# A change to a kernel

A Trainium2 kernel in Tile. Each change is traced through the code before it is run; then its result is given, and at the end why.

## The inputs

From the reference program:

~~~python
D_MODEL = 2048
BATCH = 1
SEQ = 512
DEPTH = 1
CHUNK = 64
QBLOCK = 128
FOX_HEADS = 16
FOX_HEAD_DIM = 64
FOX_WIDTH = FOX_HEADS * FOX_HEAD_DIM
MLA_HEADS = 8
MLA_NOPE_DIM = 128
MLA_ROPE_DIM = 64
MLA_V_DIM = 128
MLA_Q_LORA = 512
MLA_KV_LORA = 256
MLA_QK_DIM = MLA_NOPE_DIM + MLA_ROPE_DIM
MLA_WIDTH = MLA_HEADS * MLA_V_DIM
ROPE_THETA = 10000.0
D_FF = 4 * D_MODEL
LN_EPS = 1e-5
RMS_EPS = 1e-6
N_ADA = 6
IN_SPLITS = (3 * FOX_WIDTH, FOX_HEADS, MLA_Q_LORA, MLA_KV_LORA, MLA_ROPE_DIM, D_MODEL, D_MODEL)
D_IN = sum(IN_SPLITS)
kernel_name = 'hybrid_fox_mla_sqrelu_block'
_drawn_inputs = setup_inputs
def setup_inputs(seed: int = 0) -> dict:
    key = jax.random.key(seed)
    ks = jax.random.split(key, 24)
    beta = (8.0 * DEPTH) ** -0.25
    f32 = jnp.float32
    def nrm(k, shape, fan_in, mult=1.0):
        return jax.random.normal(k, shape, f32) * (fan_in ** -0.5) * mult
    def gain(k, shape):
        return 1.0 + 0.02 * jax.random.normal(k, shape, f32)
    def bias(k, shape):
        return 0.02 * jax.random.normal(k, shape, f32)
    return {
        'x': jax.random.normal(ks[0], (BATCH, SEQ, D_MODEL), f32),
        'c': jax.random.normal(ks[1], (BATCH, D_MODEL), f32),
        'w_ada': nrm(ks[2], (DEPTH, D_MODEL, N_ADA * D_MODEL), D_MODEL),
        'b_ada': bias(ks[3], (DEPTH, N_ADA * D_MODEL)),
        'w_in': nrm(ks[4], (DEPTH, D_MODEL, D_IN), D_MODEL),
        'b_forget': jax.random.uniform(ks[5], (DEPTH, FOX_HEADS), f32, minval=1.0, maxval=5.0),
        'g_q_norm': gain(ks[6], (DEPTH, MLA_Q_LORA)),
        'w_q_up': nrm(ks[7], (DEPTH, MLA_Q_LORA, MLA_HEADS * MLA_QK_DIM), MLA_Q_LORA),
        'g_kv_norm': gain(ks[8], (DEPTH, MLA_KV_LORA)),
        'w_kv_up': nrm(ks[9], (DEPTH, MLA_KV_LORA, MLA_HEADS * (MLA_NOPE_DIM + MLA_V_DIM)), MLA_KV_LORA),
        'w_branch_fox': nrm(ks[10], (DEPTH, FOX_WIDTH, D_MODEL), FOX_WIDTH),
        'w_branch_mla': nrm(ks[11], (DEPTH, MLA_WIDTH, D_MODEL), MLA_WIDTH),
        'w_out': nrm(ks[12], (DEPTH, D_MODEL, D_MODEL), D_MODEL, beta),
        'ln1_g': gain(ks[13], (DEPTH, D_MODEL)),
        'ln1_b': bias(ks[14], (DEPTH, D_MODEL)),
        'w_mlp_up': nrm(ks[15], (DEPTH, D_MODEL, D_FF), D_MODEL),
        'w_mlp_down': nrm(ks[16], (DEPTH, D_FF, D_MODEL), D_FF, beta),
        'ln2_g': gain(ks[17], (DEPTH, D_MODEL)),
        'ln2_b': bias(ks[18], (DEPTH, D_MODEL)),
    }
def setup_inputs(seed=0):
    import zlib
    import numpy as np
    out = dict(_drawn_inputs(seed))
    spreads = {}
    factors = {'g_q_norm': 8.0,
     'w_q_up': 3.512,
     'g_kv_norm': 8.0,
     'ln1_g': 2.758,
     'ln1_b': 2.81,
     'ln2_g': 2.83,
     'ln2_b': 2.843}
    for name, (base, spread) in spreads.items():
        noise = np.random.default_rng([zlib.crc32(name.encode()), seed]).standard_normal(out[name].shape)
        drawn = base * np.exp(spread * noise) if base else spread * noise
        out[name] = __import__('jax').numpy.asarray(drawn.astype(out[name].dtype))
    for name, factor in factors.items():
        out[name] = (out[name] * factor).astype(out[name].dtype)
    return out
~~~

## The kernel

This version passes the check below. Parts that the changes do not touch are left out, as marked.

~~~python
import math
from contextlib import ExitStack
import numpy as np
import concourse.bass as bass
import concourse.tile as tile
from concourse import mybir
from concourse._compat import with_exitstack
F32 = mybir.dt.float32
F32R = mybir.dt.float32r
BF16 = mybir.dt.bfloat16
AF = mybir.ActivationFunctionType
ALU = mybir.AluOpType
AX = mybir.AxisListType
P = 128
S = 512
D = 2048
KT = D // P
NT = S // P
FH = 16
FW = 1024
QL = 512
KVL = 256
RD = 64
MH = 8
DFF = 4 * D
LN_EPS = 1e-5
RMS_EPS = 1e-6
ALPHA = 2.0**0.25
MLA_SCALE = 192.0**-0.5
RB = 3
HB = 4
BIG = 1.0e37
HUGE = 3.0e38
NFB = DFF // 512
OFF_V = 2048
OFF_CQ = 3088
OFF_GA = 3920
OFF_GB = 5968
CONST_F32 = 4 * P + S + S
CONST_BF = 4 * P
def host_constants():
# ... lines 42 to 55 left out
    ).astype(np.float32)
    ang = (pos[:, None] * inv_freq[None, :]).astype(np.float32)
    cos = np.cos(ang).astype(np.float32).T
    sin = np.sin(ang).astype(np.float32).T
# ... lines 60 to 62 left out
    b[:, 0:P] = np.eye(P)
    b[:, P : 2 * P] = np.where(idx[None, :] <= idx[:, None], 0.0, BIG)
    b[:, 2 * P : 3 * P] = np.where(idx[None, :] // 64 <= idx[:, None] // 64, 0.0, BIG)
    b = b[:, : 3 * P]
    return c, b.astype(mybir.dt.np(BF16))
def f(t):
    return t.bitcast(F32)
@with_exitstack
def tile_block(
# ... lines 72 to 81 left out
    g_kv_norm,
    w_kv_up,
    w_branch_fox,
    w_branch_mla,
# ... lines 86 to 95 left out
):
    nc = tc.nc
    PSUM = bass.MemoryType.PSUM
    def pool(name, bufs=1, side="left", space=None):
        st = ExitStack()
        kw = {} if space is None else {"space": space}
        if space is None:
            kw["side"] = side
        p = st.enter_context(tc.tile_pool(name=name, bufs=bufs, reuse_waits="tile", **kw))
        return p, st
    def dram(shape, name):
        return tc.dram_tile(list(shape), F32, name=name)
    gate_d = [dram([P, S], f"gate_d{i}") for i in range(2 * KT)]
    ada_d = [dram([1, 512], f"ada_d{i}") for i in range(8)]
# ... lines 110 to 115 left out
    cc = cp.tile([P, 4 * P], F32, name="cc")
    nc.sync.dma_start(cc, const_f[:, 0 : 4 * P])
    ident = cc[:, 0:P]
    tri = cc[:, P : 2 * P]
    ones = cc[:, 2 * P : 3 * P]
    rotm = cc[:, 3 * P : 4 * P]
    cb = cp.tile([P, 3 * P], BF16, name="cb")
    nc.gpsimd.dma_start(cb, const_b)
    identb = cb[:, 0:P]
    mask_fox = cb[:, P : 2 * P]
    mask_mla = cb[:, 2 * P : 3 * P]
    cols = cp.tile([P, P], F32, name="cols")
    cols2 = cp.tile([P, 8], F32, name="cols2")
    g1c, b1c = cols[:, 96:112], cols[:, 112:128]
    csil = cp.tile([P, KT], F32, name="csil")
    sh2 = cp.tile([P, KT], F32, name="sh2")
    sc2 = cp.tile([P, KT], F32, name="sc2")
    ga2 = cp.tile([P, KT], F32, name="ga2")
    ba2 = cp.tile([P, KT], F32, name="ba2")
    bfb = cp.tile([P, FH], F32, name="bfb")
    b_row = b_ada[0:1, :]
    def bank(name, tag="m", bufs=2, pl=None):
        return (pl or ps).tile([P, 512], F32, name=name, tag=tag, bufs=bufs)
    def gbanks(name, pl=None):
        return [bank(f"{name}_{j}", "g", 6, pl) for j in range(4)]
    def wload(src, nk, ncol, heads=None, out=None):
        raw = wp.tile([P, 1024], F32, name="raw", tag="raw", bufs=RB)
        rv = raw[:, : nk * ncol].rearrange("p (k c) -> p k c", k=nk)
        nc.sync.dma_start(rv, src.rearrange("(k p) c -> p k c", p=P))
        whs, wls = [], []
        for k in range(nk):
            if out is None:
                hi = wp.tile([P, 512], F32R, name="whi", tag="whi", bufs=HB)[:, :ncol]
                lo = wp.tile([P, 512], F32R, name="wlo", tag="wlo", bufs=HB)[:, :ncol]
            else:
                hi, lo = out[k]
            if heads is None:
                parts = [(rv[:, k], hi, lo)]
            else:
                nh, a, b = heads
                s4 = rv[:, k].rearrange("p (h c) -> p h c", h=nh)
                parts = []
                for o0, c0, cw in ((0, 0, a), (nh * a, a, b)):
                    d = [t[:, o0 : o0 + nh * cw].rearrange("p (h c) -> p h c", h=nh) for t in (hi, lo)]
                    parts.append((s4[:, :, c0 : c0 + cw], d[0], d[1]))
            for r_, h_, l_ in parts:
                nc.scalar.copy(h_, r_)
                nc.vector.tensor_sub(l_, r_, f(h_))
            whs.append(hi)
            wls.append(lo)
        return whs, wls
    def mm3(o, ah, al, bh, bl, start, stop):
        nc.tensor.matmul(o, ah, bh, start=start, stop=False)
        nc.tensor.matmul(o, ah, bl, start=False, stop=False)
        nc.tensor.matmul(o, al, bh, start=False, stop=stop)
    def group_fm(w, c0, ncol, acts, kts, name, done, pl=None, cols_=slice(0, S)):
        hold = {}
        def step(i):
            if i == 0:
                hold["b"] = gbanks(name, pl)
            ks = kts[i : i + 2]
            nk = len(ks)
            wh, wl = wload(w[ks[0] * P : (ks[-1] + 1) * P, c0 : c0 + ncol], nk, ncol)
            fin = i + nk == len(kts)
            todo = [(j, kk) for j in range(4) for kk in range(nk)]
            if i + nk < len(kts):
                todo.sort(key=lambda z: z[1])
            for j, kk in todo:
                ah, al = acts[ks[kk]]
                cs = slice(j * P, (j + 1) * P)
                mm3(
                    hold["b"][j][:, cols_], wh[kk][:, cs], wl[kk][:, cs], ah[:, cols_], al[:, cols_],
                    i + kk == 0, fin and kk == nk - 1,
                )
            if fin:
                done(hold["b"])
        return [lambda i=i: step(i) for i in range(0, len(kts), 2)]
    def group_tm(w, c0, ncol, acts, kts, name, done, pl=None, toks=range(NT), spread=1):
        hold = {}
        n = len(kts)
        def step(i):
# ... lines 197 to 199 left out
            ks = kts[i : i + 2]
            nk = len(ks)
            hold["w"].append((i, *wload(w[ks[0] * P : (ks[-1] + 1) * P, c0 : c0 + ncol], nk, ncol)))
            if i // 2 >= n // 2 - spread and i + 2 < n:
                return
            todo = [(b_, ic, kk) for b_ in range(len(toks)) for ic in range(len(hold["w"])) for kk in range(nk)]
            if i + 2 < n:
                todo.sort(key=lambda z: z[1:])
            for b_, ic, kk in todo:
                i0, wh, wl = hold["w"][ic]
                ah, al = acts[kts[i0 + kk] - kts[0]]
                cs = slice(toks[b_] * P, (toks[b_] + 1) * P)
                mm3(
                    hold["b"][b_][:, :ncol], ah[:, cs], al[:, cs], wh[kk], wl[kk],
                    i0 + kk == 0, i0 + kk == n - 1,
                )
            hold["w"] = []
            if i + nk == n:
                done(hold["b"])
        return [lambda i=i: step(i) for i in range(0, n, 2)]
    def merge(*lists, lo=0.0, hi=1.0):
        order = []
        for n, l in enumerate(lists):
            b0, b1 = (lo, hi) if n else (0.0, 1.0)
            order += [(b0 + (i + 0.5) / len(l) * (b1 - b0), n, i) for i in range(len(l))]
        order.sort()
        for _, n, i in order:
            lists[n][i]()
    def rstd(pl, v, n, tag):
        y = pl.tile([P, n], F32, name=f"rs_y_{tag}")
        t = pl.tile([P, n], F32, name=f"rs_t_{tag}")
        nc.scalar.activation(y, v, AF.Sqrt)
        nc.vector.reciprocal(y, y)
        nc.vector.tensor_mul(t, y, y)
        nc.vector.scalar_tensor_tensor(t, t, -0.5, v, ALU.mult, ALU.mult)
        nc.vector.scalar_tensor_tensor(y, t, 1.5, y, ALU.add, ALU.mult)
        return y
    qk_p, st_qk = pool("qk")
    qT = [qk_p.tile([P, S], F32, name=f"qT{i}") for i in range(8)]
    kT = [qk_p.tile([P, S], F32, name=f"kT{i}") for i in range(8)]
    vp, st_v = pool("v")
    v = vp.tile([P, NT, FW], F32, name="v")
    zf = vp.tile([P, NT, FH], F32, name="zf")
    up_, st_u = pool("u", side="right")
    u = [
        (up_.tile([P, S], F32R, name=f"uh{k}"), up_.tile([P, S], F32R, name=f"ul{k}"))
# ... lines 246 to 249 left out
    craw = sp.tile([P, KT], F32, name="craw")
    nc.sync.dma_start(craw, c.rearrange("b (p k) -> (b p) k", p=P))
    rows = sp.tile([P, P], F32, name="rows")
# ... lines 253 to 255 left out
    rows2 = sp.tile([8, P], F32, name="rows2")
# ... lines 257 to 264 left out
    def gemv_steps(cols_at, w, holds, pms=None):
        def step(k0, nk):
            apl = ada_pool["p"]
            rvs = []
            for c0, hold in zip(cols_at, holds):
                if k0 == 0:
                    hold.append(apl.tile([P, 512], F32, name="acc", tag="acc", bufs=3))
                raw = apl.tile([P, 1024], F32, name="araw", tag="araw", bufs=4 if apl is ap_ else 3)
# ... lines 273 to 289 left out
        nk = 1024 // w
        return [lambda k0=k0: step(k0, nk) for k0 in range(0, KT, nk)]
    def gemv_cols(acc, w, n):
        pm = bank(n)
        for j in range(w // P):
            nc.tensor.matmul(
                pm[:, j : j + 1], acc[:, j * P : (j + 1) * P], ones[:, 0:1], start=True, stop=True
            )
        return pm
# ... lines 299 to 301 left out
    def x_step(ka, nk):
        xs = sp.tile([P, NT, 2 * P], F32, name="xs", tag="xs", bufs=2)[:, :, : nk * P]
        nc.sync.dma_start(xs, xv[:, :, ka * P : (ka + nk) * P])
        for kk in range(nk):
            px = bank(f"px{ka + kk}")
            for t in range(NT):
                nc.tensor.transpose(px[:, t * P : (t + 1) * P], xs[:, t, kk * P : (kk + 1) * P], ident)
            xT[ka + kk] = sp.tile([P, S], F32, name=f"xT{ka + kk}", tag="xT", bufs=8)
            nc.scalar.copy(xT[ka + kk], px)
    def mod_steps(bi):
        ka, kb = blocks[bi]
        w = (kb - ka) * P
        nk = kb - ka
# ... lines 315 to 320 left out
        def finish():
            scb = sp.tile([P, 4], F32, name="scb", tag="scb", bufs=2)
            shb = sp.tile([P, 4], F32, name="shb", tag="shb", bufs=2)
            if pms:
                for pm, acc, ofs, dst in ((pms[0], hs[0], KT, scb), (pms[1], hh[0], 0, shb)):
                    for j in range(nk):
                        nc.tensor.matmul(
                            pm[j][:, 0:1], acc[:, j * P : (j + 1) * P], ones[:, 0:1], start=False, stop=True
                        )
                        bc = cols[:, ofs + ka + j : ofs + ka + j + 1]
                        if ofs:
                            nc.vector.scalar_tensor_tensor(
                                dst[:, j : j + 1], pm[j][:, 0:1], 1.0, bc, ALU.add, ALU.add
                            )
                        else:
                            nc.vector.tensor_add(dst[:, j : j + 1], pm[j][:, 0:1], bc)
            else:
                pm = gemv_cols(hs[0], w, f"pms{bi}")
                nc.vector.scalar_tensor_tensor(
                    scb[:, :nk], pm[:, :nk], 1.0, cols[:, KT + ka : KT + kb], ALU.add, ALU.add
                )
                pm = gemv_cols(hh[0], w, f"pmh{bi}")
                nc.vector.tensor_add(shb[:, :nk], pm[:, :nk], cols[:, ka:kb])
            for kt in range(ka, kb):
                j = kt - ka
# ... lines 346 to 348 left out
                nc.vector.tensor_sub(u[kt][1], xT[kt], f(u[kt][0]))
        return steps + [finish]
    def qk_steps(bi):
        ka, kb = blocks[bi]
        steps = []
        for g in range(4):
            def done(banks, g=g):
                scale = -0.125 if g < 2 else 1.0
                for j, dst in enumerate((qT + kT)[4 * g : 4 * g + 4]):
                    if bi == 0:
                        nc.scalar.activation(dst, banks[j], AF.Copy, scale=scale)
                    elif j % 2 == 0:
                        tmp = sp.tile([P, S], F32, name="tmp", tag="tmp", bufs=2)
                        nc.scalar.activation(tmp, banks[j], AF.Copy, scale=scale)
                        nc.gpsimd.tensor_add(dst, dst, tmp)
                    else:
                        nc.vector.scalar_tensor_tensor(dst, banks[j], scale, dst, ALU.mult, ALU.add)
            steps += group_fm(w_in[0], g * 512, 512, u, list(range(ka, kb)), f"qk{bi}_{g}", done)
        return steps
    all_k = list(range(KT))
    v_upto = (0, 1)
    def v_steps(ka, kb):
        steps = []
        for g, (c0, cw) in enumerate(((0, 348), (348, 346), (694, 346))):
            def v_done(banks, g=g, c0=c0, cw=cw):
                c1 = min(c0 + cw, FW)
                for t in range(NT):
                    if ka == 0:
                        nc.scalar.copy(v[:, t, c0:c1], banks[t][:, : c1 - c0])
                    else:
                        nc.vector.tensor_add(v[:, t, c0:c1], banks[t][:, : c1 - c0], v[:, t, c0:c1])
                    if g == 2:
                        nc.vector.tensor_add(
                            zf[:, t, :], banks[t][:, FW - c0 : cw], bfb if ka == 0 else zf[:, t, :]
                        )
            steps += group_tm(
                w_in[0], OFF_V + c0, cw, u[ka:kb], all_k[ka:kb], f"v{ka}_{g}", v_done
            )
        return steps
    steps = mod_steps(0)
    merge(steps[:-1])
    pc = bank("pc")
    nc.tensor.transpose(pc[:, 0:P], rows, ident)
    nc.tensor.transpose(pc[:, P : P + 6], rows2[0:6, :], ident[0:6, 0:6])
    nc.vector.tensor_copy(cols, pc[:, 0:P])
    nc.vector.tensor_copy(cols2[:, 0:6], pc[:, P : P + 6])
    steps[-1]()
    for bi in range(len(blocks)):
        if bi + 1 < len(blocks):
            merge(
                qk_steps(bi) + (v_steps(*blocks[bi]) if bi in v_upto else []),
                mod_steps(bi + 1),
                hi=0.8,
            )
        else:
            merge(qk_steps(bi))
    merge(v_steps(4, KT))
    st_s.close()
    st_a.close()
    lp, st_l = pool("lat")
    cq = [
        (lp.tile([P, S], F32R, name=f"cqh{k}"), lp.tile([P, S], F32R, name=f"cql{k}")) for k in range(4)
    ]
    ckv = [
        (lp.tile([P, S], F32R, name=f"ckh{k}"), lp.tile([P, S], F32R, name=f"ckl{k}")) for k in range(2)
    ]
    krh = lp.tile([P, S], F32R, name="krh")
    krl = lp.tile([P, S], F32R, name="krl")
    rope = lp.tile([P, 2 * S], F32, name="rope")
    nc.gpsimd.dma_start(rope, const_f[:, 4 * P :])
    cosT, sinT = rope[:, 0:S], rope[:, S : 2 * S]
    ncum = lp.tile([P, NT, FH], F32, name="ncum")
    tp, st_t = pool("lat_tmp", side="right")
    at = [tp.tile([P, 896], F32, name=f"at{t}") for t in range(NT)]
    ss = tp.tile([P, 2, NT], F32, name="ss")
    for g in range(2):
        def a_done(banks, g=g):
            for t in range(NT):
                nc.scalar.copy(at[t][:, 416 * g : 416 * (g + 1)], banks[t][:, :416])
        merge(group_tm(w_in[0], OFF_CQ + 416 * g, 416, u, all_k, f"a{g}", a_done))
    e = tp.tile([P, NT, FH], F32, name="e")
    w1 = tp.tile([P, NT, FH], F32, name="w1")
    t1 = tp.tile([P, NT, FH], F32, name="t1")
    l1 = tp.tile([P, NT, FH], F32, name="l1")
# ... lines 433 to 445 left out
    for t in range(NT):
        for j in range(t + 1):
            nc.tensor.matmul(
                pcum[:, t * FH : (t + 1) * FH], tri if j == t else ones, zf[:, j, :],
                start=(j == 0), stop=(j == t),
            )
    cum = tp.tile([P, NT, FH], F32, name="cum")
# ... lines 453 to 455 left out
    for t in range(NT):
        nc.tensor.transpose(pct[0:FH, t * P : (t + 1) * P], cum[:, t, :], ident)
    cumT = tp.tile([FH, S], F32, name="cumT")
    nc.vector.tensor_copy(cumT, pct[0:FH, :])
    nc.gpsimd.dma_start(cum_d, cumT)
    junk = tp.tile([P, 512], F32, name="junk")
    for t in range(NT):
# ... lines 463 to 473 left out
    for k in range(6):
        pt = bank(f"lt{k}")
        for t in range(NT):
            nc.tensor.transpose(pt[:, t * P : (t + 1) * P], at[t][:, k * P : (k + 1) * P], ident)
        dh, dl = cq[k] if k < 4 else ckv[k - 4]
        gcol = cols2[:, k : k + 1]
        nc.scalar.activation(dh, pt, AF.Copy, scale=gcol)
        nc.vector.scalar_tensor_tensor(dl, pt, gcol, f(dh), ALU.mult, ALU.subtract)
    def apply_rope(pl, src, pr, name):
        nc.tensor.matmul(pr, rotm, src, start=True, stop=True)
        t = pl.tile([P, S], F32, name=f"{name}_t", tag="db", bufs=2)
        nc.vector.tensor_mul(t, pr, sinT)
        nc.vector.tensor_mul(src, src, cosT)
        nc.vector.tensor_add(src, src, t)
    pkr = bank("pkr")
    for t in range(NT):
        nc.tensor.transpose(pkr[:, t * P : (t + 1) * P], at[t][:, 768:896], ident)
    kr = tp.tile([P, S], F32, name="kr")
    nc.scalar.copy(kr, pkr)
    apply_rope(tp, kr, bank("pkr2"), "kr")
    nc.scalar.copy(krh, kr)
    nc.vector.tensor_sub(krl, kr, f(krh))
    st_t.close()
    gp, st_g = pool("gates", side="right")
    ada_pool["p"], st_a = pool("ada2", side="right")
    def bg_ada(*which):
        holds = [[] for _ in which]
        def finish():
            for (vi, blk), (acc,) in zip(which, holds):
                n = f"bg{vi}_{blk}"
                if vi in (1, 2):
# ... lines 505 to 507 left out
                    if vi == 1:
                        nc.vector.tensor_add(sh2[:, k0 : k0 + 4], pm[:, 0:4], bc)
                    else:
                        nc.vector.scalar_tensor_tensor(
                            sc2[:, k0 : k0 + 4], pm[:, 0:4], 1.0, bc, ALU.add, ALU.add
                        )
                else:
                    pm = bank(n, pl=psl["p"] or ps)
                    nc.tensor.matmul(pm[0:1, :], ones[:, 0:1], acc, start=True, stop=True)
                    br = ada_pool["p"].tile([1, 512], F32, name="br", tag="br", bufs=1)
                    nc.sync.dma_start(br, b_row[:, (2 + vi) * D + blk * 512 : (2 + vi) * D + (blk + 1) * 512])
                    nc.vector.tensor_add(br, br, pm[0:1, :])
                    nc.gpsimd.dma_start(ada_d[(vi // 3) * 4 + blk], br)
        return gemv_steps([(2 + vi) * D + blk * 512 for vi, blk in which], 512, holds) + [finish]
    gate_steps, bg_steps = [], []
    for g in range(8):
        def g_done(banks, g=g):
            for j in range(4):
                sg = gp.tile([P, S], F32, name="sg", tag="sg", bufs=3)
                nc.scalar.activation(sg, banks[j], AF.Sigmoid)
                nc.gpsimd.dma_start(gate_d[4 * g + j], sg)
        gate_steps += group_fm(w_in[0], OFF_GA + 512 * g, 512, u, all_k, f"g{g}", g_done, ps)
    for vi in (1, 2, 0):
# ... lines 531 to 540 left out
    psa, st_psa = pool("psa", space=PSUM)
    fp, st_f = pool("att", side="right")
    def hilo(shape, name):
        return tuple(fp.tile(shape, F32R, name=f"{name}{n}") for n in "hl")
    qn = [hilo([P, S], f"qn{j}") for j in range(2)]
    kn = [hilo([P, S], f"kn{j}") for j in range(2)]
    vmh, vml = hilo([P, NT, 2, P], "vm")
    qrz = [hilo([P, S], f"qr{j}") for j in range(2)]
    PT_OFF = (0, 512, 896, 1152)
    PTH = [fp.tile([P, 1408], F32R, name=f"pth{i}") for i in range(2)]
    PTL = [fp.tile([P, 1408], F32R, name=f"ptl{i}") for i in range(2)]
    for i in range(2):
        nc.gpsimd.memset(f(PTH[i][:, 1152:1280]), 0.0)
        nc.gpsimd.memset(f(PTL[i][:, 1152:1280]), 0.0)
    qz = [hilo([P, S], f"qz{j}") for j in range(2)]
    for par in range(2):
        for t in qrz[par] + qz[par]:
            nc.gpsimd.memset(f(t[RD * (1 - par) : RD * (2 - par), :]), 0.0)
    PB = 4
    LAG = (1, 3, 6)
    def p_transpose(pt, i, slot, name):
        tr = bank(f"{name}_tr", tag="tr", bufs=2, pl=psa)
        for j in range(i + 1):
            nc.tensor.transpose(tr[:, j * P : (j + 1) * P], pt[:, j * P : (j + 1) * P], ident)
        for j0 in range(0, i + 1, 2):
            if j0 == i:
                sv = tr[:, j0 * P : (j0 + 1) * P]
                dh, dl = (t[slot][:, PT_OFF[j0] : PT_OFF[j0] + P] for t in (PTH, PTL))
            else:
                b0, step = ((i - 1) * P, 3 * P) if j0 == 0 else (PT_OFF[2], 2 * P)
                sv = tr[:, j0 * P : (j0 + 2) * P].rearrange("p (j q) -> p j q", j=2)
                dh, dl = (
                    t[slot][:, b0 : b0 + 2 * step].rearrange("p (j q) -> p j q", j=2)[:, :, P : 2 * P]
                    for t in (PTH, PTL)
                )
            nc.scalar.copy(dh, sv)
            nc.vector.tensor_sub(dl, sv, f(dh))
    def pv(vh, vl, slot, name):
        o = bank(f"{name}_pv", tag="pv", bufs=1, pl=psa)
        for j in range(NT):
            c0 = min(j, 2) * P
            pc_ = slice(PT_OFF[j], PT_OFF[j] + S - c0)
            mm3(o[:, c0:S], vh[:, j, :], vl[:, j, :], PTH[slot][:, pc_], PTL[slot][:, pc_], j == 0, j == NT - 1)
        return o
    def fox_prep(pr):
        kh = fp.tile([P, S], F32R, name=f"kh{pr}", tag="kh", bufs=2)
        kl = fp.tile([P, S], F32R, name=f"kl{pr}", tag="kl", bufs=2)
        nc.scalar.copy(kh, kT[pr])
        nc.vector.tensor_sub(kl, kT[pr], f(kh))
        vh = fp.tile([P, NT, P], F32R, name=f"vh{pr}", tag="vh", bufs=2)
        vl = fp.tile([P, NT, P], F32R, name=f"vl{pr}", tag="vl", bufs=2)
        vs = v[:, :, pr * P : (pr + 1) * P]
        nc.scalar.copy(vh, vs)
        nc.gpsimd.tensor_sub(vl, vs, f(vh))
        return kh, kl, vh, vl
    fox_state = {}
    def fox_units(h):
        pr, par = divmod(h, 2)
        rows_ = slice(RD * par, RD * (par + 1))
        qh, ql = qz[par]
        def prep():
            if par == 0:
                fox_state[pr] = fox_prep(pr)
            nc.scalar.copy(qh[rows_, :], qT[pr][rows_, :])
            nc.vector.tensor_sub(ql[rows_, :], qT[pr][rows_, :], f(qh[rows_, :]))
            ck = fp.tile([P, S], F32, name=f"ck{h}", tag="ck", bufs=2)
            nc.sync.dma_start(ck, cum_d[h : h + 1, :].broadcast_to([P, S]))
            fox_state["ck", h] = ck
        def scores(i):
            kh, kl, _, _ = fox_state[pr]
            ck = fox_state["ck", h]
            n = (i + 1) * P
            nn = max(n, 256)
            nm = f"f{h}_{i}"
            db = fp.tile([P, S], F32, name=f"{nm}_db", tag="db", bufs=2)
            nc.gpsimd.tensor_add(db[:, :n], ck[:, :n], ncum[:, i, h : h + 1].broadcast_to([P, n]))
            sc = bank(f"{nm}_sc", tag="sc", bufs=2, pl=psa)
            qs = slice(i * P, (i + 1) * P)
            mm3(sc[:, :nn], qh[:, qs], ql[:, qs], kh[:, :nn], kl[:, :nn], True, False)
            nc.tensor.matmul(sc[:, qs], identb, mask_fox, start=False, stop=True)
            pt = fp.tile([P, S], F32, name=f"{nm}_p", tag="p", bufs=PB)
            mx = fp.tile([P, 1], F32, name=f"{nm}_mx", tag="mx", bufs=6)
            nc.vector.tensor_tensor_reduce(
                pt[:, :n], sc[:, :n], db[:, :n], 1.0, HUGE, ALU.add, ALU.min, accum_out=mx
            )
            return pt, mx, pt[:, :n]
        def tail(slot):
            _, _, vh, vl = fox_state[pr]
            o = pv(vh, vl, slot, f"f{h}")
            nc.scalar.copy(qT[pr][rows_, :], o[rows_, :])
        return prep, scores, tail, f"f{h}"
    def mla_up(m):
        upb = [bank(f"qu{m}_{j}", tag="up", bufs=3, pl=psa) for j in range(3)]
        for k0 in (0, 2):
            wh, wl = wload(w_q_up[0][k0 * P : (k0 + 2) * P, m * 384 : (m + 1) * 384], 2, 384, (2, P, RD))
            for j in range(3):
                for kk in range(2):
                    ah, al = cq[k0 + kk]
                    cs = slice(j * P, (j + 1) * P)
                    mm3(upb[j], wh[kk][:, cs], wl[kk][:, cs], ah, al, k0 + kk == 0, k0 + kk == 3)
        for j in range(2):
            qh, ql = qn[j]
            nc.scalar.activation(qh, upb[j], AF.Copy, scale=-MLA_SCALE)
            nc.vector.scalar_tensor_tensor(ql, upb[j], -MLA_SCALE, f(qh), ALU.mult, ALU.subtract)
        qr = fp.tile([P, S], F32, name=f"qr{m}", tag="db", bufs=2)
        nc.scalar.activation(qr, upb[2], AF.Copy, scale=-MLA_SCALE)
        apply_rope(fp, qr, bank(f"qrr{m}", tag="up", bufs=3, pl=psa), f"qr{m}")
        for j in range(2):
            rows_ = slice(RD * j, RD * (j + 1))
            nc.scalar.copy(qrz[j][0][rows_, :], qr[rows_, :])
            nc.vector.tensor_sub(qrz[j][1][rows_, :], qr[rows_, :], f(qrz[j][0][rows_, :]))
        wh, wl = wload(w_kv_up[0][:, m * 512 : (m + 1) * 512], 2, 512, (2, P, P))
        for j in range(2):
            o = bank(f"ku{m}_{j}", tag="up", bufs=3, pl=psa)
            for kk in range(2):
                cs = slice(j * P, (j + 1) * P)
                mm3(o, wh[kk][:, cs], wl[kk][:, cs], ckv[kk][0], ckv[kk][1], kk == 0, kk == 1)
            kh, kl = kn[j]
            nc.scalar.copy(kh, o)
            nc.vector.tensor_sub(kl, o, f(kh))
        for t0 in range(0, NT, 2):
            o = bank(f"vu{m}_{t0}", tag="up", bufs=3, pl=psa)
            for t in (t0, t0 + 1):
                ov = o[:, (t - t0) * 256 : (t - t0 + 1) * 256]
                for kk in range(2):
                    ts_ = slice(t * P, (t + 1) * P)
                    mm3(
                        ov, ckv[kk][0][:, ts_], ckv[kk][1][:, ts_], wh[kk][:, 256:512], wl[kk][:, 256:512],
                        kk == 0, kk == 1,
                    )
            dh = vmh[:, t0 : t0 + 2].rearrange("p t h c -> p (t h c)")
            dl = vml[:, t0 : t0 + 2].rearrange("p t h c -> p (t h c)")
            nc.scalar.copy(dh, o)
            nc.vector.tensor_sub(dl, o, f(dh))
    def mla_units(h):
        m, j = divmod(h, 2)
        def prep():
            pass
        def scores(i):
            n = (i + 1) * P
            nn = max(n, 256)
            nm = f"m{h}_{i}"
            sc = bank(f"{nm}_sc", tag="sc", bufs=2, pl=psa)
            qs = slice(i * P, (i + 1) * P)
            mm3(sc[:, :nn], qn[j][0][:, qs], qn[j][1][:, qs], kn[j][0][:, :nn], kn[j][1][:, :nn], True, False)
            mm3(sc[:, :nn], qrz[j][0][:, qs], qrz[j][1][:, qs], krh[:, :nn], krl[:, :nn], False, False)
            nc.tensor.matmul(sc[:, qs], identb, mask_mla, start=False, stop=True)
            pt = fp.tile([P, S], F32, name=f"{nm}_p", tag="p", bufs=PB)
            mx = fp.tile([P, 1], F32, name=f"{nm}_mx", tag="mx", bufs=6)
            nc.vector.tensor_reduce(mx, sc[:, :n], axis=AX.X, op=ALU.min)
            return pt, mx, sc[:, :n]
        def tail(slot):
            o = pv(vmh[:, :, j, :], vml[:, :, j, :], slot, f"m{h}")
            nc.scalar.copy(kT[h], o)
        return prep, scores, tail, f"m{h}"
    order = [("up", 0)]
    for m in range(3):
# ... lines 698 to 701 left out
    step_no = 0
    def advance(force=False):
        nonlocal step_no
        step_no += 1
        while pend and (pend[0][0] <= step_no or force):
            pend.pop(0)[1]()
    def later(lag, fn):
        pend.append((step_no + lag, fn))
        pend.sort(key=lambda z: z[0])
    nh = 0
    for kind, n_ in order:
        if kind == "up":
            mla_up(n_)
            continue
        prep, scores, tail, hn = (fox_units if kind == "f" else mla_units)(n_)
        prep()
        slot = nh % 2
        nh += 1
        for i in range(NT):
            advance()
            pt, mx, src = scores(i)
            n = (i + 1) * P
            rsum = fp.tile([P, 1], F32, name=f"{hn}_{i}_rs", tag="rsum", bufs=6)
            nc.scalar.activation(pt[:, :n], src, AF.Exp, bias=mx, scale=-1.0, accum_out=rsum)
            def norm(pt=pt, rsum=rsum, n=n, nm=f"{hn}_{i}"):
                rinv = fp.tile([P, 1], F32, name=f"{nm}_ri", tag="rinv", bufs=6)
                nc.vector.reciprocal(rinv, rsum)
                nc.vector.tensor_scalar_mul(pt[:, :n], pt[:, :n], rinv)
            later(LAG[0], norm)
            later(LAG[1], lambda pt=pt, i=i, slot=slot, nm=f"{hn}_{i}": p_transpose(pt, i, slot, nm))
        later(LAG[2], lambda tail=tail, slot=slot: tail(slot))
    advance(True)
    st_f.close()
    st_psa.close()
    warm = cp.tile([P, 1], F32, name="warm")
# ... lines 737 to 742 left out
    def y_tiles(n):
        return [tuple(yp.tile([P, S], F32R, name=f"{n}{c_}{k}") for c_ in "hl") for k in range(8)]
    def y_split(dst, src):
        nc.scalar.copy(dst[0], src)
        nc.vector.tensor_sub(dst[1], src, f(dst[0]))
    yf, ym = y_tiles("yf"), y_tiles("ym")
    for k in range(8):
        y_split(yf[k], qT[k])
    y_steps = [lambda k=k: y_split(ym[k], kT[k]) for k in range(8)]
    st_qk.close()
    mp, st_m = pool("merged")
    mg = [
        (mp.tile([P, S], F32R, name=f"mgh{k}"), mp.tile([P, S], F32R, name=f"mgl{k}")) for k in range(KT)
# ... lines 756 to 761 left out
    for g in range(4):
        m1s = []
        def fox_done(banks, g=g, m1s=m1s):
            for j in range(4):
                s1 = bp.tile([P, S], F32, name="s1", tag="s1", bufs=2)
                nc.gpsimd.dma_start(s1, gate_d[4 * g + j])
                m1 = bp.tile([P, S], F32, name="m1", tag="m1", bufs=5)
                nc.vector.tensor_mul(m1, banks[j], s1)
                m1s.append(m1)
        def mla_done(banks, g=g, m1s=m1s):
            for j in range(4):
                s2 = bp.tile([P, S], F32, name="s2", tag="s2", bufs=2)
                nc.gpsimd.dma_start(s2, gate_d[KT + 4 * g + j])
                m2 = bp.tile([P, S], F32, name="m2", tag="m2", bufs=2)
                nc.vector.tensor_mul(m2, banks[j], s2)
                nc.vector.tensor_add(m2, m2, m1s[j])
                mh, ml = mg[4 * g + j]
                nc.scalar.copy(mh, m2)
                nc.vector.tensor_sub(ml, m2, f(mh))
# ... lines 781 to 789 left out
    res = [rp.tile([P, D], F32, name=f"res{t}") for t in range(NT)]
    st1 = [rp.tile([P, 4, 6], F32, name=f"st1_{t}") for t in range(NT)]
# ... lines 792 to 795 left out
    def o_done(banks, g, toks):
        op = opp["p"]
        cs = slice(g * 512, (g + 1) * 512)
        g1b = op.tile([P, 512], F32, name="g1b", tag="g1b", bufs=1)
        nc.sync.dma_start(g1b, ada_d[g].broadcast_to([P, 512]))
        for bk, t in zip(banks, toks):
            tm = op.tile([P, 512], F32, name="tm", tag="tm", bufs=2)
            nc.vector.tensor_mul(tm, bk, g1b)
            nc.vector.scalar_tensor_tensor(res[t][:, cs], res[t][:, cs], ALPHA, tm, ALU.mult, ALU.add)
            nc.vector.bn_stats(st1[t][:, g, :], res[t][:, cs])
    def out_steps(g, toks, spread=1):
        return group_tm(
            w_out[0], g * 512, 512, mg, all_k, f"o{g}_{toks[0]}", lambda b_: o_done(b_, g, toks), ps, toks, spread
        )
    def normalise(t):
        mv = rp.tile([P, 2], F32, name=f"mv1_{t}")
        nc.vector.bn_aggr(mv, st1[t])
        ve = rp.tile([P, 1], F32, name=f"ve1_{t}")
        nc.vector.tensor_scalar_add(ve, mv[:, 1:2], LN_EPS)
        y = rstd(rp, ve, 1, f"n1{t}")
        nc.vector.tensor_scalar(res[t], res[t], mv[:, 0:1], y, ALU.subtract, ALU.mult)
    def u2_steps(half):
        hs_ = slice(half * 256, half * 256 + 256)
        def step(k):
            pt = bank(f"yt{half}_{k}", pl=ps)
            for kk in (k, k + 1):
# ... lines 822 to 826 left out
                tt = opp["p"].tile([P, 256], F32, name="tt", tag="tt", bufs=3)
# ... lines 828 to 840 left out
    u2 = [
        (u2p.tile([P, S], F32R, name=f"u2h{k}"), u2p.tile([P, S], F32R, name=f"u2l{k}")) for k in range(KT)
# ... lines 843 to 849 left out
    def mlp_up(fb, half=None, hs=None):
        hs = [] if hs is None else hs
        ts_ = slice(0, S) if half is None else slice(half * 256, half * 256 + 256)
        def done(banks):
            for j in range(4):
                if len(hs) == j:
                    hs.append([hp.tile([P, S], F32R, name=n, tag=n, bufs=6) for n in ("hh", "hl")])
                hh, hl = hs[j]
                r = hp.tile([P, S], F32, name="r", tag="r", bufs=4)
                nc.scalar.activation(r[:, ts_], banks[j][:, ts_], AF.Relu)
                nc.vector.tensor_mul(r[:, ts_], r[:, ts_], banks[j][:, ts_])
                nc.scalar.copy(hh[:, ts_], r[:, ts_])
                nc.vector.tensor_sub(hl[:, ts_], r[:, ts_], f(hh[:, ts_]))
        return hs, group_fm(w_mlp_up[0], fb * 512, 512, u2, all_k, f"u{fb}_{half}", done, ps, ts_)
    prev, steps = mlp_up(0, 0)
    merge(steps, u2_steps(1), lo=0.1, hi=0.9)
    st_o.close()
    merge(mlp_up(0, 1, prev)[1])
    acc = [hp.tile([P, D], F32, name=f"macc{t}") for t in range(NT)]
    g2b = hp.tile([P, D], F32, name="g2b")
# ... lines 870 to 873 left out
            def done(banks, g=g):
                cs = slice(g * 512, (g + 1) * 512)
                for t in range(NT):
                    ac = acc[t][:, cs]
                    if fb == 0:
                        nc.vector.tensor_copy(ac, banks[t])
                    else:
                        nc.vector.tensor_add(ac, ac, banks[t])
                    if fb == NFB - 2:
                        nc.gpsimd.tensor_mul(ac, ac, g2b[:, cs])
                        nc.gpsimd.tensor_add(res[t][:, cs], res[t][:, cs], ac)
# ... lines 885 to 889 left out
    def residual(cb):
        cs = slice(cb * 512, (cb + 1) * 512)
        g1t = hp.tile([P, 512], F32, name=f"g1t{cb}", tag="r", bufs=4)
        b1t = hp.tile([P, 512], F32, name=f"b1t{cb}", tag="r", bufs=4)
        nc.gpsimd.dma_start(g1t, ln1_g[0:1, cs].broadcast_to([P, 512]))
        nc.gpsimd.dma_start(b1t, ln1_b[0:1, cs].broadcast_to([P, 512]))
        nc.scalar.mul(g1t, g1t, ALPHA)
        nc.scalar.mul(b1t, b1t, ALPHA)
        for t in range(NT):
            nc.vector.tensor_mul(res[t][:, cs], res[t][:, cs], g1t)
            nc.vector.tensor_add(res[t][:, cs], res[t][:, cs], b1t)
# ... lines 901 to 910 left out
    g2t = ep.tile([P, D], F32, name="g2t")
    b2t = ep.tile([P, D], F32, name="b2t")
# ... lines 913 to 916 left out
    for g in range(4):
        for k0 in (0, 2):
            wts[g, k0] = wload(
# ... lines 920 to 922 left out
                else [[lw.tile([P, 512], F32R, name=f"lw{n}{g}_{k0}_{k}") for n in "hl"] for k in range(2)],
            )
    for t in range(NT):
        st = ep.tile([P, 4, 6], F32, name=f"st2_{t}")
# ... lines 927 to 937 left out
        mv = ep.tile([P, 2], F32, name=f"mv2_{t}")
        nc.vector.bn_aggr(mv, st)
        ve = ep.tile([P, 1], F32, name=f"ve2_{t}")
        nc.vector.tensor_scalar_add(ve, mv[:, 1:2], LN_EPS)
        y = rstd(ep, ve, 1, f"n2{t}")
        nm = ep.tile([P, 1], F32, name=f"nm2_{t}")
# ... lines 944 to 958 left out
_INS = [
# ... lines 960 to 962 left out
def kernel(**inputs):
# ... lines 964 to 970 left out
    for name, a in feed:
        arrays[f"in_{name}_dram"] = a
        args.append(
            nc.dram_tensor(f"in_{name}_dram", a.shape, mybir.dt.from_np(a.dtype), kind="ExternalInput").ap()
        )
    args.append(nc.dram_tensor("out_0_dram", (1, S, D), F32, kind="ExternalOutput").ap())
# ... lines 977 to 981 left out
~~~

## The check

Each version is built for the chip and then run in the instruction-level simulator with its race detector on. The run must end, and the outputs must be finite and agree with the reference within bounds. A version can fail by a data race, a semaphore race, a deadlock, NaN or inf, wrong values, a read of memory that it has not written, or a refusal by the build. The simulator fills memory that was never written with NaN and refuses most reads of bytes that still belong to an earlier tile. Tile gives a tile its slot at its first write; tiles of one tag take their slots in the order in which the code first writes them, while other ready work may be reordered; a deadlock over slots is found when the kernel is built.

## Change 1, to the kernel above

~~~diff
--- before.py
+++ after.py
@@ -141,7 +141,16 @@
     def wload(src, nk, ncol, heads=None, out=None):
         raw = wp.tile([P, 1024], F32, name="raw", tag="raw", bufs=RB)
         rv = raw[:, : nk * ncol].rearrange("p (k c) -> p k c", k=nk)
-        nc.sync.dma_start(rv, src.rearrange("(k p) c -> p k c", p=P))
+        sv = src.rearrange("(k p) c -> p k c", p=P)
+        if heads is None:
+            nc.sync.dma_start(rv, sv)
+        else:
+            nh, a, b = heads
+            for k in range(nk):
+                s4 = sv[:, k].rearrange("p (h c) -> p h c", h=nh)
+                for o0, c0, cw in ((0, 0, a), (nh * a, a, b)):
+                    d = rv[:, k, o0 : o0 + nh * cw].rearrange("p (h c) -> p h c", h=nh)
+                    nc.sync.dma_start(d, s4[:, :, c0 : c0 + cw])
         whs, wls = [], []
         for k in range(nk):
             if out is None:
@@ -149,18 +158,8 @@
                 lo = wp.tile([P, 512], F32R, name="wlo", tag="wlo", bufs=HB)[:, :ncol]
             else:
                 hi, lo = out[k]
-            if heads is None:
-                parts = [(rv[:, k], hi, lo)]
-            else:
-                nh, a, b = heads
-                s4 = rv[:, k].rearrange("p (h c) -> p h c", h=nh)
-                parts = []
-                for o0, c0, cw in ((0, 0, a), (nh * a, a, b)):
-                    d = [t[:, o0 : o0 + nh * cw].rearrange("p (h c) -> p h c", h=nh) for t in (hi, lo)]
-                    parts.append((s4[:, :, c0 : c0 + cw], d[0], d[1]))
-            for r_, h_, l_ in parts:
-                nc.scalar.copy(h_, r_)
-                nc.vector.tensor_sub(l_, r_, f(h_))
+            nc.scalar.copy(hi, rv[:, k])
+            nc.vector.tensor_sub(lo, rv[:, k], f(hi))
             whs.append(hi)
             wls.append(lo)
         return whs, wls
@@ -412,8 +411,8 @@
     ckv = [
         (lp.tile([P, S], F32R, name=f"ckh{k}"), lp.tile([P, S], F32R, name=f"ckl{k}")) for k in range(2)
     ]
-    krh = lp.tile([P, S], F32R, name="krh")
-    krl = lp.tile([P, S], F32R, name="krl")
+    HALF = (slice(0, RD), slice(RD, 2 * RD))
+    krp = [lp.tile([P, S], F32R, name=f"krp{j}") for j in range(2)]
     rope = lp.tile([P, 2 * S], F32, name="rope")
     nc.gpsimd.dma_start(rope, const_f[:, 4 * P :])
     cosT, sinT = rope[:, 0:S], rope[:, S : 2 * S]
@@ -491,8 +490,9 @@
     kr = tp.tile([P, S], F32, name="kr")
     nc.scalar.copy(kr, pkr)
     apply_rope(tp, kr, bank("pkr2"), "kr")
-    nc.scalar.copy(krh, kr)
-    nc.vector.tensor_sub(krl, kr, f(krh))
+    for j in range(2):
+        nc.scalar.copy(krp[j][HALF[j], :], kr[HALF[j], :])
+        nc.vector.tensor_sub(krp[1 - j][HALF[j], :], kr[HALF[j], :], f(krp[j][HALF[j], :]))
     st_t.close()
     gp, st_g = pool("gates", side="right")
     ada_pool["p"], st_a = pool("ada2", side="right")
@@ -545,19 +545,16 @@
     qn = [hilo([P, S], f"qn{j}") for j in range(2)]
     kn = [hilo([P, S], f"kn{j}") for j in range(2)]
     vmh, vml = hilo([P, NT, 2, P], "vm")
-    qrz = [hilo([P, S], f"qr{j}") for j in range(2)]
+    qrq = hilo([P, S], "qr")
+    qrl = fp.tile([P, S], F32R, name="qrl")
     PT_OFF = (0, 512, 896, 1152)
     PTH = [fp.tile([P, 1408], F32R, name=f"pth{i}") for i in range(2)]
     PTL = [fp.tile([P, 1408], F32R, name=f"ptl{i}") for i in range(2)]
     for i in range(2):
         nc.gpsimd.memset(f(PTH[i][:, 1152:1280]), 0.0)
         nc.gpsimd.memset(f(PTL[i][:, 1152:1280]), 0.0)
-    qz = [hilo([P, S], f"qz{j}") for j in range(2)]
-    for par in range(2):
-        for t in qrz[par] + qz[par]:
-            nc.gpsimd.memset(f(t[RD * (1 - par) : RD * (2 - par), :]), 0.0)
     PB = 4
-    LAG = (1, 3, 6)
+    LAG = (2, 3, 6)
     def p_transpose(pt, i, slot, name):
         tr = bank(f"{name}_tr", tag="tr", bufs=2, pl=psa)
         for j in range(i + 1):
@@ -583,31 +580,36 @@
             mm3(o[:, c0:S], vh[:, j, :], vl[:, j, :], PTH[slot][:, pc_], PTL[slot][:, pc_], j == 0, j == NT - 1)
         return o
     def fox_prep(pr):
-        kh = fp.tile([P, S], F32R, name=f"kh{pr}", tag="kh", bufs=2)
-        kl = fp.tile([P, S], F32R, name=f"kl{pr}", tag="kl", bufs=2)
-        nc.scalar.copy(kh, kT[pr])
-        nc.vector.tensor_sub(kl, kT[pr], f(kh))
         vh = fp.tile([P, NT, P], F32R, name=f"vh{pr}", tag="vh", bufs=2)
         vl = fp.tile([P, NT, P], F32R, name=f"vl{pr}", tag="vl", bufs=2)
         vs = v[:, :, pr * P : (pr + 1) * P]
         nc.scalar.copy(vh, vs)
         nc.gpsimd.tensor_sub(vl, vs, f(vh))
-        return kh, kl, vh, vl
+        kp, qq = (
+            [fp.tile([P, S], F32R, name=f"{n}{pr}_{par}", tag=f"{n}{par}", bufs=b_) for par in range(2)]
+            for n, b_ in (("kp", 2), ("qq", 2))
+        )
+        ql = fp.tile([P, S], F32R, name=f"ql{pr}", tag="ql", bufs=2)
+        for par in range(2):
+            own, oth = HALF[par], HALF[1 - par]
+            nc.scalar.copy(kp[par][own, :], kT[pr][own, :])
+            nc.vector.tensor_sub(kp[par][oth, :], kT[pr][own, :], f(kp[par][own, :]))
+            nc.scalar.copy(qq[par][own, :], qT[pr][own, :])
+            nc.scalar.copy(qq[par][oth, :], qT[pr][own, :])
+            nc.vector.tensor_sub(ql[own, :], qT[pr][own, :], f(qq[par][own, :]))
+        return kp, qq, ql, vh, vl
     fox_state = {}
     def fox_units(h):
         pr, par = divmod(h, 2)
-        rows_ = slice(RD * par, RD * (par + 1))
-        qh, ql = qz[par]
+        rows_ = HALF[par]
         def prep():
             if par == 0:
                 fox_state[pr] = fox_prep(pr)
-            nc.scalar.copy(qh[rows_, :], qT[pr][rows_, :])
-            nc.vector.tensor_sub(ql[rows_, :], qT[pr][rows_, :], f(qh[rows_, :]))
             ck = fp.tile([P, S], F32, name=f"ck{h}", tag="ck", bufs=2)
             nc.sync.dma_start(ck, cum_d[h : h + 1, :].broadcast_to([P, S]))
             fox_state["ck", h] = ck
         def scores(i):
-            kh, kl, _, _ = fox_state[pr]
+            kp, qq, ql, _, _ = fox_state[pr]
             ck = fox_state["ck", h]
             n = (i + 1) * P
             nn = max(n, 256)
@@ -616,7 +618,8 @@
             nc.gpsimd.tensor_add(db[:, :n], ck[:, :n], ncum[:, i, h : h + 1].broadcast_to([P, n]))
             sc = bank(f"{nm}_sc", tag="sc", bufs=2, pl=psa)
             qs = slice(i * P, (i + 1) * P)
-            mm3(sc[:, :nn], qh[:, qs], ql[:, qs], kh[:, :nn], kl[:, :nn], True, False)
+            nc.tensor.matmul(sc[:, :nn], qq[par][:, qs], kp[par][:, :nn], start=True, stop=False)
+            nc.tensor.matmul(sc[:, :nn], ql[rows_, qs], kp[par][rows_, :nn], start=False, stop=False)
             nc.tensor.matmul(sc[:, qs], identb, mask_fox, start=False, stop=True)
             pt = fp.tile([P, S], F32, name=f"{nm}_p", tag="p", bufs=PB)
             mx = fp.tile([P, 1], F32, name=f"{nm}_mx", tag="mx", bufs=6)
@@ -625,7 +628,7 @@
             )
             return pt, mx, pt[:, :n]
         def tail(slot):
-            _, _, vh, vl = fox_state[pr]
+            _, _, _, vh, vl = fox_state[pr]
             o = pv(vh, vl, slot, f"f{h}")
             nc.scalar.copy(qT[pr][rows_, :], o[rows_, :])
         return prep, scores, tail, f"f{h}"
@@ -646,26 +649,28 @@
         nc.scalar.activation(qr, upb[2], AF.Copy, scale=-MLA_SCALE)
         apply_rope(fp, qr, bank(f"qrr{m}", tag="up", bufs=3, pl=psa), f"qr{m}")
         for j in range(2):
-            rows_ = slice(RD * j, RD * (j + 1))
-            nc.scalar.copy(qrz[j][0][rows_, :], qr[rows_, :])
-            nc.vector.tensor_sub(qrz[j][1][rows_, :], qr[rows_, :], f(qrz[j][0][rows_, :]))
-        wh, wl = wload(w_kv_up[0][:, m * 512 : (m + 1) * 512], 2, 512, (2, P, P))
+            own, oth = HALF[j], HALF[1 - j]
+            nc.scalar.copy(qrq[j][own, :], qr[own, :])
+            nc.scalar.copy(qrq[j][oth, :], qr[own, :])
+            nc.vector.tensor_sub(qrl[own, :], qr[own, :], f(qrq[j][own, :]))
+        wh, wl = wload(w_kv_up[0][:, m * 512 : (m + 1) * 512], 2, 512)
         for j in range(2):
             o = bank(f"ku{m}_{j}", tag="up", bufs=3, pl=psa)
             for kk in range(2):
-                cs = slice(j * P, (j + 1) * P)
+                cs = slice(j * 256, j * 256 + P)
                 mm3(o, wh[kk][:, cs], wl[kk][:, cs], ckv[kk][0], ckv[kk][1], kk == 0, kk == 1)
             kh, kl = kn[j]
             nc.scalar.copy(kh, o)
             nc.vector.tensor_sub(kl, o, f(kh))
+        wv = [[w_.rearrange("p (h c) -> p h c", h=2)[:, :, P : 2 * P] for w_ in l] for l in (wh, wl)]
         for t0 in range(0, NT, 2):
             o = bank(f"vu{m}_{t0}", tag="up", bufs=3, pl=psa)
             for t in (t0, t0 + 1):
-                ov = o[:, (t - t0) * 256 : (t - t0 + 1) * 256]
+                ov = o[:, (t - t0) * 256 : (t - t0 + 1) * 256].rearrange("p (h c) -> p h c", h=2)
                 for kk in range(2):
                     ts_ = slice(t * P, (t + 1) * P)
                     mm3(
-                        ov, ckv[kk][0][:, ts_], ckv[kk][1][:, ts_], wh[kk][:, 256:512], wl[kk][:, 256:512],
+                        ov, ckv[kk][0][:, ts_], ckv[kk][1][:, ts_], wv[0][kk], wv[1][kk],
                         kk == 0, kk == 1,
                     )
             dh = vmh[:, t0 : t0 + 2].rearrange("p t h c -> p (t h c)")
@@ -674,6 +679,7 @@
             nc.vector.tensor_sub(dl, o, f(dh))
     def mla_units(h):
         m, j = divmod(h, 2)
+        rr = HALF[j]
         def prep():
             pass
         def scores(i):
@@ -683,7 +689,8 @@
             sc = bank(f"{nm}_sc", tag="sc", bufs=2, pl=psa)
             qs = slice(i * P, (i + 1) * P)
             mm3(sc[:, :nn], qn[j][0][:, qs], qn[j][1][:, qs], kn[j][0][:, :nn], kn[j][1][:, :nn], True, False)
-            mm3(sc[:, :nn], qrz[j][0][:, qs], qrz[j][1][:, qs], krh[:, :nn], krl[:, :nn], False, False)
+            nc.tensor.matmul(sc[:, :nn], qrq[j][:, qs], krp[j][:, :nn], start=False, stop=False)
+            nc.tensor.matmul(sc[:, :nn], qrl[rr, qs], krp[j][rr, :nn], start=False, stop=False)
             nc.tensor.matmul(sc[:, qs], identb, mask_mla, start=False, stop=True)
             pt = fp.tile([P, S], F32, name=f"{nm}_p", tag="p", bufs=PB)
             mx = fp.tile([P, 1], F32, name=f"{nm}_mx", tag="mx", bufs=6)
~~~

### Trace

1. The hunks in order.
 - `wload`: the head permutation moves from the split copies to the DMAs into `raw`. Each `k` then has one `scalar.copy` and one `tensor_sub`.
 - `lat` pool: `krh`/`krl` become `krp[0..1]`, and `HALF` is new.
 - After `apply_rope(tp, kr, ...)`: four half-partition writes into `krp`.
 - `att` pool: `qrz` and `qz` with their memsets go; `qrq = hilo([P, S], "qr")` and `qrl = fp.tile([P, S], F32R, name="qrl")` come. `LAG[0]` goes from 1 to 2.
 - `fox_prep`: tags `kp0`, `kp1`, `qq0`, `qq1`, `ql`, two slots each, replace `kh`/`kl`.
 - `fox_units`: per-head q copies removed, scores use two matmuls, and `tail` unpacks five values.
 - `mla_up`: writes `qrq`/`qrl`; the kv load is unpermuted with offsets `j * 256` and views `wv`.
 - `mla_units`: the rope scores use two matmuls.

2. `wload` with `(2, P, RD)`: `sv[:, k]` is [128, 384], viewed as [128, 2, 192]. The first DMA takes columns 0:128 of each head into raw columns 0:256; the second takes 128:192 of each head into 256:384. Together 256+128 = 384 columns, all written for k=0 and k=1. The destination keeps partitions in dim 0. The copies read `rv[:, k]` with 384 columns into `hi[:, :384]`. Tile orders the two DMAs of each `k` before that `k`'s copy. Layout matches the removed parts.

3. Unpermuted kv load: per head 256 columns, nope then v. `cs` is 0:128 for j=0 and 256:384 for j=1, which are the nope columns. `wv` selects 128:256 and 384:512 as [128, 2, 128]. `ov` has shape [128, 2, 128] over 256 contiguous fp32 in half a bank. `vmh[:, t0:t0+2]` flattened is t, h, c, matching two 256-column halves. The strided moving operand keeps unit step inside each run. Values agree.

4. `krp`: j=0 writes `krp[0][0:64]` = hi and `krp[1][0:64]` = lo. j=1 writes `krp[1][64:128]` = hi and `krp[0][64:128]` = lo. Does that need the two halves of `kr` to be equal? The old code zeroed the other half of `qrz[j]`, so head 1 already drew its rope key from rows 64:128 and head 0 from rows 0:64. Both must therefore hold the shared rope key. The lines filling `at[t][:, 832:896]` are left out, but that use fixes their content. All 128 rows of both tiles are written before any score matmul reads them.

5. Fox operands. `qq[par]` holds qh in both halves; `kp[par]` holds kh in its own half and kl in the other. The 128-row matmul gives qh·kh + qh·kl; `ql[rows_, qs]` against `kp[par][rows_, :nn]` gives ql·kh. These are the three terms of the old `mm3`. Two-input subtractions take both SBUF inputs from the same start partition (0 or 64), so the cross-quadrant VectorE hazard is absent; only the output starts elsewhere.

6. Could the 64-row matmuls collide in PSUM? The Trainium skill, on PSUM, reports collisions for writes from different row tiles of one tiling mode into one bank and quadrant. In `scores`, the 64-row matmul stands between 128-row matmuls that occupy its row group too. Rows 0:64 and 64:128 never write one `sc` tile, and a later tile in the same slot waits for the earlier tile's accesses. `start=True` is on the first matmul only, covering columns 0:nn on 128 partitions, and `qs` lies inside nn (i=0: 0:128 in 256; i=3: 384:512 in 512). No clash found.

7. Is `qT[pr]` overwritten too early? `fox_prep` reads both halves at the even head, before either tail is queued for that pair. Even-head `tail` writes only its own rows. `kp`, `qq`, `ql` of pair pr+1 use the second slot, and pair pr+2 waits for pair pr's score matmuls, which need nothing from pr+2.

8. `LAG = (2, 3, 6)`: the score at step s has its norm at s+2 and transpose at s+3. At s+3, `advance` runs the transpose before `scores` claims a new `p` slot: p tiles s, s+1, s+2, then s+3, which is four of `PB = 4`. `rsum` lives two steps against six slots. Ordering holds, and norm still precedes the transpose.

9. New names in the `att` pool, bufs=1. `hilo` expands `name=f"{name}{n}" for n in "hl"`, so `hilo([P, S], "qr")` makes `qrh` and `qrl`. The next line makes another tile with `name="qrl"`. Neither gives a tag. What serves as the tag? `qT`, `kT` and `mg` are built in comprehensions inside one-slot pools, all entries live at once, with only the names differing; everything repeatedly named in the printed code (`raw`, `sg`, `tmp`) passes an explicit tag. The default there must follow the name. Hence `qrq[1]` and the new `qrl` share tag `qrl` and one slot. The old names `qr0h`, `qr0l`, `qr1h`, `qr1l` were distinct.

10. Running `mla_up(0)` with that slot. For j=0: `qrq[0][0:64]` and `qrq[0][64:128]` are written from `qrh`; then `tensor_sub(qrl[own, :], ...)` is the first write of tile `qrl` and takes the single slot. For j=1: `nc.scalar.copy(qrq[j][own, :], qr[own, :])` is the first write of `qrq[1]` and needs the same slot. It frees only after every access to `qrl`, among them `tensor_sub(qrl[own, :], qr[own, :], f(qrq[j][own, :]))` for j=1. That subtraction reads `qrq[1]`, which has no slot yet. The copy waits for the subtraction's tile to be released, and the subtraction waits for the copy.

11. Can reordering escape? If `qrq[1]` went first, its release would need its score matmuls for all later `m`, whose rewrites follow those of `qrl`; in j=1 the subtraction still needs `qrq[1]` live alongside `qrl`. Both tiles are persistent and one slot cannot hold them. The cycle is independent of timing.

12. Space: twelve 2 KiB tiles leave (`qrz` 4, `qz` 4, `kh`/`kl` 4) and thirteen arrive nominally, or twelve slots with the shared name. Growth is at most 2 KiB; the full total cannot be formed from printed lines.

13. Weighing: arithmetic, layouts, lags and PSUM flags hold. The name collision is certain on every schedule and is met while the build assigns slots, before any simulation. The remaining doubt is whether the builder keeps equal names apart or rejects them. The forecast is a slot deadlock between `qrq[1]` and `qrl`.

Verdict before the run: it deadlocks (chance of passing: 10 in 100).

### Result

The version deadlocked.

~~~text
DeadlockException: Deadlock detected!
Tile qrl_6481 (needed by I-6571, InstTensorCopy from kernel.py::653) is waiting for a slot of tag 'qrl' (without tag= or offset=, a tile's tag is its name) of pool 'att' (bufs=1); all of that tag's slots are held by qrl_6482.
Tile kp3_0_7766 (needed by I-7771, InstTensorCopy from kernel.py::595) is waiting for a slot of tag 'kp0' of pool 'att' (bufs=2); all of that tag's slots are held by kp1_0_6995, kp2_0_7351.
Tile qq3_0_7768 (needed by I-7773, InstTensorCopy from kernel.py::597) is waiting for a slot of tag 'qq0' of pool 'att' (bufs=2); all of that tag's slots are held by qq1_0_6997, qq2_0_7353.
Tile kp3_1_7767 (needed by I-7776, InstTensorCopy from kernel.py::595) is waiting for a slot of tag 'kp1' of pool 'att' (bufs=2); all of that tag's slots are held by kp1_1_6996, kp2_1_7352.
Tile qq3_1_7769 (needed by I-7778, InstTensorCopy from kernel.py::597) is waiting for a slot of tag 'qq1' of pool 'att' (bufs=2); all of that tag's slots are held by qq1_1_6998, qq2_1_7354.
Tile ck4_7366 (needed by I-7367, InstDMACopy from kernel.py::609) is waiting for a slot of tag 'ck' of pool 'att' (bufs=2); all of that tag's slots are held by ck2_7010, ck3_7108.
Tile f2_1_db_7056 (needed by I-7057, InstTensorTensor from kernel.py::618) is waiting for a slot of tag 'db' of pool 'att' (bufs=2); all of that tag's slots are held by f2_0_db_7020, qr0_6560.
Tile m1_2_sc_6960 (needed by I-6961, InstMatmult from kernel.py::167) is waiting for a slot of tag 'sc' of pool 'psa' (bufs=2); all of that tag's slots are held by m1_0_sc_6899, m1_1_sc_6936.
Tile vh3_7762 (needed by I-7764, InstTensorCopy from kernel.py::586) is waiting for a slot of tag 'vh' of pool 'att' (bufs=2); all of that tag's slots are held by vh1_6991, vh2_7347.
[cut]
~~~

## Trying a fix

Step 9 found this fault: `qrl_6481`, wanted by I-6571 at line 653, is `qrq[1]` from `hilo([P, S], "qr")`, and the holder `qrl_6482` is the separate tile `qrl`, one slot of `att`. The other printed waits follow from it; the list is cut. Distinct names are needed.

~~~diff
--- before.py
+++ after.py
@@ -546,5 +546,5 @@
     kn = [hilo([P, S], f"kn{j}") for j in range(2)]
     vmh, vml = hilo([P, NT, 2, P], "vm")
-    qrq = hilo([P, S], "qr")
+    qrq = [fp.tile([P, S], F32R, name=f"qrq{j}") for j in range(2)]
     qrl = fp.tile([P, S], F32R, name="qrl")
     PT_OFF = (0, 512, 896, 1152)
~~~

The names `qrq0`, `qrq1` and `qrl` give three tags with one slot each, so the copy no longer waits for the subtraction's tile. The pool grows by one 2 KiB tile per partition, a net of one above the kernel before the change, and the full total rests on left-out lines. A second fault could have been hidden: the half-partition writes across quadrants, or the 64-row matmuls. The traced values and lags favour a pass. Chance of passing: 82 in 100.

The patched version was refused by the build.

~~~text
ValueError: Not enough space for pool "att" with 96.5625 kb per partition, max_allocated=0 in MemoryType.SB. There was 95.65625 kb per partition left
  Pool allocated at kernel.py:104
  line 985, in kernel: tile_block(tc, *args)
~~~

### A second try, on top of the first

The first try's cause held: the slot cycle is gone, and its added 2 KiB brings out a space limit. The message gives `att` 96.5625 kb against 95.65625. Recounted in KiB: `qn`, `kn`, `vm` 24; `qrq`, `qrl` 6; `PTH`, `PTL` 22; `vh`, `vl` 8; `kp`, `qq`, `ql` 20; `ck` 4; `db` 4; `p` 8; eighteen padded columns 0.5625. The shared name had hidden one tile. The shortfall is 0.90625, so one 2 KiB slot must go. `ql` can give it: only `scores` reads it, and every score of a pair precedes the next pair's `fox_prep` in program order, while delayed tails use only `vh` and `vl`. Shrinking `p` would instead break the count of `LAG`.

~~~diff
--- before.py
+++ after.py
@@ -590,5 +590,5 @@
             for n, b_ in (("kp", 2), ("qq", 2))
         )
-        ql = fp.tile([P, S], F32R, name=f"ql{pr}", tag="ql", bufs=2)
+        ql = fp.tile([P, S], F32R, name=f"ql{pr}", tag="ql", bufs=1)
         for par in range(2):
             own, oth = HALF[par], HALF[1 - par]
~~~

The pool falls to 94.5625 kb, 1.09375 below the limit. The new wait is the next pair's first `tensor_sub` into `ql` on the previous pair's last score matmul; that matmul and all it waits for stand earlier in the code, so no cycle arises. A later fault in values or in the 64-row matmuls could still show, since no patched version has yet been simulated, but the trace's layouts and lags hold. Chance of passing: 86 in 100.

The patched version passed the check.

The pass confirms distinct names and the space total, though the patched version was not run on a chip. The patch cures the fault for the check. It gives up overlap of the next pair's `ql` split with the earlier pair's scores; dropping one `ck` slot would save the same space. The second try is wrong that shrinking `p` would break the count of `LAG`: at step s+3 `advance` runs the transpose of tile s before `scores` first writes tile s+3, so three slots suffice in program order, at the price of a wait on that transpose. "every score of a pair precedes the next pair's `fox_prep`" rests on left-out lines of `order`, and "The other printed waits follow from it" is only likely.

## Why change 1 failed

The first message states the deciding rule: without `tag=` or `offset=`, a tile's tag is its name. Step 9 inferred it. Before the change every name that `hilo` built in `att` was different, so each persistent tile had a slot of its own.

The second run adds a rule of space: a pool takes, on each partition, the sum over its tags of slots times tile size, and it is refused when that sum exceeds what the pools open beside it leave. Before the change `att` took 94.5625 kb. The shared tag kept that total although the change brought one more tile than it removed. Giving that tile its own slot went past the limit, and one `ql` slot less brings the pool back to the old total.

On a chip. The build stops while the instructions are being ordered, so no program exists and nothing reaches a chip.

The trace in hindsight. The forecast was right. Steps 9 and 10 decided it: the first inferred that an untagged tile's tag follows its name, and the second ran `mla_up(0)` to the copy that waits and the subtraction that keeps the slot. One detail of step 10 is false: both halves of `qrq[0]` are written from `qr`, while `qrh` is the name of the tile `qrq[0]` itself. The cycle does not depend on it. Step 12 recounts correctly, and its growth of 2 KiB is what the second run refused. The total of `att` can be formed from printed lines; the space left for it cannot. Step 4 rested on left-out lines for the rope columns. The first message settles the doubt in step 13 about equal names. The failing version never reached the simulator; the patched version did, and its pass bears out the values of steps 2 to 6 together, with no hunk tested alone.

To carry over. When a change adds untagged tiles to a one-slot pool, expand every name that a helper such as `hilo` builds and compare the full names: two tiles that are live together under one name share one slot and can stop the build. Then total the pool again with each tile in a slot of its own, since a shared name also hides the space that the second tile needs.
